# A change to a kernel

A Trainium2 kernel in raw Bass. Each change is traced through the code before it is run; then its result is given, and at the end why.

## The inputs

From the reference program:

~~~python
D_MODEL = 1024
BATCH = 1
SEQ = 512
DEPTH = 2
GRID_W = 64
CTX_LEN = 256
HEAD_DIM = 64
N_HEADS_TOTAL = D_MODEL // HEAD_DIM
A_HEADS = N_HEADS_TOTAL // 2
A_KV_HEADS = A_HEADS // 4
A_REP = A_HEADS // A_KV_HEADS
B_HEADS = N_HEADS_TOTAL // 4
C_HEADS = N_HEADS_TOTAL // 4
DIFF_DIM = HEAD_DIM // 2
WIN_H_MAX = 8
WIN_W = 16
Q_BLOCK = 128
FFN_DIM = ((8 * D_MODEL // 3 + 127) // 128) * 128
ROPE_THETA = 10000.0
EPS = 1e-6
IN_SIZES = (A_HEADS * HEAD_DIM, A_KV_HEADS * HEAD_DIM, A_KV_HEADS * HEAD_DIM,
            B_HEADS * HEAD_DIM, B_HEADS * HEAD_DIM, B_HEADS * HEAD_DIM,
            C_HEADS * HEAD_DIM, C_HEADS * HEAD_DIM, C_HEADS * HEAD_DIM)
IN_COLS = A_HEADS * HEAD_DIM + 2 * A_KV_HEADS * HEAD_DIM + 3 * B_HEADS * HEAD_DIM + 3 * C_HEADS * HEAD_DIM
CHUNK = 64
QBLOCK = 128
MIX_WIDTH = D_MODEL
CONV_WIDTH = MIX_WIDTH // 4
CONV_K = 3
ATT_WIDTH = (MIX_WIDTH - CONV_WIDTH) // 2
DSA_HEADS = ATT_WIDTH // HEAD_DIM
ROPE_DIM = HEAD_DIM // 4
def setup_inputs(seed=0):
    out = dict(first_inputs(seed))
    for name, value in second_inputs(seed + 1).items():
        if name != "x":
            out[name + "_2"] = value
    return out
def setup_inputs(seed=0):
    import zlib
    import numpy as np
    out = dict(_drawn_inputs(seed))
    spreads = {}
    factors = {'b_ada': 3.048,
     'g_norm1': 8.0,
     'gq_a': 8.0,
     'gk_a': 8.0,
     'gq_b': 8.0,
     'gk_b': 8.0,
     'rpb_b': 8.0,
     'gq_c': 8.0,
     'gk_c': 8.0,
     'lambda_q1': 8.0,
     'lambda_k1': 8.0,
     'lambda_q2': 8.0,
     'lambda_k2': 6.825,
     'g_subln': 21.672,
     'g_norm2': 8.0,
     'conv_b': 8.0,
     'rel_bias_2': 3.241}
    for name, (base, spread) in spreads.items():
        noise = np.random.default_rng([zlib.crc32(name.encode()), seed]).standard_normal(out[name].shape)
        drawn = base * np.exp(spread * noise) if base else spread * noise
        out[name] = __import__('jax').numpy.asarray(drawn.astype(out[name].dtype))
    for name, factor in factors.items():
        out[name] = (out[name] * factor).astype(out[name].dtype)
    return out
~~~

## The kernel

This version passes the check below. Parts that the changes do not touch are left out, as marked.

~~~python
import math
from contextlib import ExitStack
import numpy as np
import concourse.bass as bass
from concourse import mybir
F32 = mybir.dt.float32
F32R = mybir.dt.float32r
I32 = mybir.dt.int32
ALU = mybir.AluOpType
ACT = mybir.ActivationFunctionType
AX = mybir.AxisListType
P = 128
D = 1024
KT = D // P
SEQ = 512
CTX = 256
MEM = 256
DEPTH = 2
GRID_W = 64
# ... lines 20 to 23 left out
FT = FFN // P
# ... lines 25 to 33 left out
NRAW = 3
NSPLIT = 3
# ... lines 36 to 38 left out
    half = dim // 2
    inv = (10000.0 ** (-np.arange(0, half, 2, dtype=np.float32) / half)).astype(np.float32)
    t = np.arange(SEQ)
    row, col = (t // GRID_W).astype(np.float32), (t % GRID_W).astype(np.float32)
# ... lines 43 to 45 left out
def constant_arrays():
    i = np.arange(P)
    eye = (i[:, None] == i[None, :]).astype(np.float32)
    mean = np.full((P, P), 1.0 / D, np.float32)
    blk64 = (i[:, None] // 64 == i[None, :] // 64).astype(np.float32)
    blk32 = (i[:, None] // 32 == i[None, :] // 32).astype(np.float32)
    pair = np.zeros((P, P), np.float32)
    pair[i[::2] + 1, i[::2]] = -1.0
    pair[i[::2], i[::2] + 1] = 1.0
    half_d = np.zeros((P, P), np.float32)
    freq = np.zeros((P, 2), np.float32)
    half_i = np.zeros((P, P), np.float32)
    for mat, period, half, c in ((half_d, 64, 8, 0), (half_i, 32, 4, 1)):
# ... lines 59 to 64 left out
    q = np.arange(P) % 64
    start = np.clip(q - WIN_W // 2, 0, GRID_W - WIN_W)
    kc = np.arange(GRID_W)
# ... lines 68 to 74 stand in the diff
def param_columns():
# ... lines 76 to 83 left out
PCOL, NPARAM = param_columns()
NGRP = -(-NPARAM // P)
GAINS = ("gq_a", "gk_a", "gq_b", "gk_b", "gq_c", "gk_c", "g_subln")
# ... lines 87 to 115 left out
            add(("mix_in", l), "w_in_2", l, 0, KT, tile["pieces"])
# ... lines 117 to 124 left out
        for step in ffn_steps(GROUPS_2, 1):
# ... lines 126 to 132 left out
ADA_FIRST = 4
# ... lines 134 to 144 left out
TOKENS = {"x": SEQ, "c": CTX}
# ... lines 146 to 179 left out
    before = [m for m in range(j) if m % 2 == j % 2 and ("blk" in tiles[m] or is_value(tiles[m]))]
# ... lines 181 to 194 left out
INDEX_FIRST, CONV_STEP = 5, 17
# ... lines 196 to 203 left out
def build(nc, A, out, counts):
# ... lines 205 to 210 left out
    def mark(name, key, by=1):
        totals[name] = totals.get(name, 0) + by
        assert (name, key) not in marked, (name, key)
        marked.add((name, key))
        counts[name, key] = totals[name]
        return sems[name], by
    def at(name, key):
        if strict:
            return sems[name], counts[name, key]
        return sems[name], counts.get((name, key), 1)
    marked = set()
    strict = bool(counts)
    with ctx:
        def sb(name, shape, dt=F32, where=ctx):
            return where.enter_context(nc.sbuf_tensor(name, shape, dt))
        XT = sb("x_t", [P, KT, SEQ])
        CT = sb("ctx_t", [P, KT, CTX])
        HH = sb("h_hi", [P, KT, SEQ], F32R)
        HL = sb("h_lo", [P, KT, SEQ], F32R)
        RAW = sb("w_raw", [P, NRAW, KT, P])
        WH = sb("w_hi", [P, NSPLIT, KT, P], F32R)
        WL = sb("w_lo", [P, NSPLIT, KT, P], F32R)
# ... lines 233 to 239 stand in the diff
        SILU = sb("silu_c", [P, KT, 2])
        SILUS = sb("silu_split", [P, KT, 4], F32R)
        SEL = sb("sum_split", [4, 2])
        HG = sb("head_gain", [P, 2, len(GAINS)])
        LAM = sb("lam", [P, 2, 4])
        RELC = sb("rel_const", [P, 12])
# ... lines 246 to 252 left out
        IW = sb("idx_weights", [P, 4, 8])
# ... lines 254 to 269 stand in the diff
        def prm_range(name, i, n):
            c = PCOL[name][0] + i
            return PRM[:, :, :].rearrange("p g c -> p (g c)")[:, c:c + n]
        ph = ExitStack()
        XN = sb("x_nat", [P, 6, D], where=ph)
        PROWS = sb("param_rows", [P, NGRP, P], where=ph)
        RPBR, RELR = RSTD[0:120, 0:P], RSTD[0:12, P:SEQ]
        WA = sb("w_ada_first", [P, 4, KT, 4 * P], where=ph)
# ... lines 278 to 280 left out
        QK = sb("qk_t", [P, 13, SEQ + CTX], where=ph)
# ... lines 282 to 285 left out
        AROW = sb("ada_rows", [4, 4 * P], where=ph)
# ... lines 287 to 297 left out
        TBK = sb("rel_bias_t", [P, 6, 256], where=ph)
        DMASK = sb("sel_mask", [P, 4, SEQ], where=ph)
# ... lines 300 to 314 left out
        ph = ExitStack()
# ... lines 316 to 328 stand in the diff
                     "rot_done", "rope_step", "scores_done", "bias_step", "neg_max", "exp_done", "mix_step", "sum_recip", "recip_turned", "recip_copied",
# ... lines 330 to 351 left out
        def wide(slot):
# ... lines 353 to 363 stand in the diff
                            sp.dma_start(to, view).then_inc(*mark("rows_in", (name, a), 16))
                for i, name in enumerate(("lambda_q1", "lambda_k1", "lambda_q2", "lambda_k2")):
                    for l in range(DEPTH):
                        sp.dma_start(LAMV[:, l, i, :], A[name][l:l + 1, :].broadcast_to([P, 32])).then_inc(
# ... lines 368 to 376 stand in the diff
                        sp.wait_ge(*at("first_lo", 4 * ADA_FIRST - 1))
                    else:
                        sp.wait_ge(*at("h_hi", (("n1", "c", l), 0)))
                if n < 4:
                    sp.dma_start(ROPE[:, n, :], A["const_rope"][:, n, :]).then_inc(*mark("rope_in", (l, n), 16))
                    return
                if (l, n) == (0, 4):
                    sp.wait_ge(*at("pad_written", "rpb"))
                part, h = (n - 4) // B_HEADS, (n - 4) % B_HEADS
                row = (l * B_HEADS + h) * 15 + 1 - part
                sp.dma_start(TB[64 * part:64 * part + 64, h, :, :],
                             bass.AP(RPB_PAD.tensor, row * 64 * P + 63, [[P - 1, 64], [64 * P, 14], [1, 64]])).then_inc(
                                 *mark("tab_in", ("win", l) if n == 11 else (l, n), 16))
# ... lines 390 to 408 stand in the diff
                    src = pieces[0][2]
                    w = A[name][layer, :, src:src + P]
                    for half in range(2):
                        sp.dma_start(RAW[64 * half:64 * half + 64, c % NRAW, 0:4, :],
                                     w[256 * half:256 * half + 256, :].rearrange("(k p) n -> p k n", p=64)).then_inc(
# ... lines 414 to 417 left out
                if name == "w_ada":
                    src = pieces[0][2]
# ... lines 420 to 431 left out
        def tok(S):
            return TOK[:, RMS.index(S), 0:TOKENS[S[1]] // P]
        LN_MEAN, LN_VAR, LN_STD, LN_SHIFT = (TOK[:, len(RMS) + i, :] for i in range(4))
        def rms_bank(S):
# ... lines 436 to 443 stand in the diff
            return S[0] in ("ln2", "ln3") and k % 4 != 3
# ... lines 445 to 601 left out
        def _(pool):
# ... lines 603 to 607 left out
            for c, (name, _, _, nk, _) in enumerate(CHUNKS):
                if c in norms:
                    S = norms[c]
                    for k in range(KT):
                        if lo_on_pool(S, k):
                            pool.wait_ge(*at("h_hi", (S, k)))
                            nc.gpsimd.tensor_tensor(HL[:, k, :], XT[:, k, :], HH[:, k, :].bitcast(F32),
# ... lines 615 to 623 stand in the diff
            def stage_end():
# ... lines 625 to 635 left out
            def weights(c):
                w = (WH[:, c % NSPLIT], WL[:, c % NSPLIT])
                pe.wait_ge(*at("w_lo", c))
                return w
            def tile_t(c, out_ap, acts, T, nk=KT, normed=None):
                w = weights(c)
# ... lines 642 to 653 stand in the diff
                                             IDENT)
# ... lines 655 to 661 stand in the diff
                for t in range(column.shape[1]):
                    m = pe.matmul(PS[:, bank, t * P:(t + 1) * P], column[:, t:t + 1].broadcast_to([P, P]), IDENT, start=True,
                                  stop=True)
# ... lines 665 to 677 stand in the diff
                    pe.wait_ge(*at("v_copied" if is_value(tiles[p]) else "blk_std", (S, p)))
            def turn_values(S, j, T):
                for t in range(T // P):
                    m = pe.transpose(PS[:, 4 + j % 2, t * P:(t + 1) * P], SQ[j % 2][:, t * P:(t + 1) * P], IDENT)
                m.then_inc(*mark("v_turned", (S, j)))
            def ada_product(out_ap, hi, lo, j):
                for k in range(2):
                    for n, w in enumerate((hi, lo)):
                        m = pe.matmul(out_ap, SILUS[:, 2 * j + k, :], w[:, k, :], start=(j == 0 and k == 0 and n == 0),
                                      stop=(j == 3 and k == 1 and n == 1))
                return m
# ... lines 689 to 697 left out
            def ada_turn(rows, out):
                for n in range(4):
                    m = pe.matmul(out(n), rows[:, n * P:(n + 1) * P], SEL[:, :], start=True, stop=True)
                return m
# ... lines 702 to 858 left out
            def layer_norm(S, mem_tiles=None):
# ... lines 860 to 865 left out
                tok_sum(RSTD, 4, b + 3, 4).then_inc(*mark("stat_done", S))
# ... lines 867 to 870 left out
                pe.wait_ge(*at("tok_mean", S))
# ... lines 872 to 910 stand in the diff
                    attend(attention_plan_1(s, l))
                    stage_end()
                    out_proj(("out", s, l), IDS["out", s, l], TOKENS[s])
                    rms_stat(("n2", s, l))
# ... lines 915 to 921 stand in the diff
                        before_last=turn_mem if l == DEPTH - 1 else None)
                    if l + 1 < DEPTH:
                        rms_stat(("n1", s, l + 1))
# ... lines 925 to 930 stand in the diff
                            pe.wait_ge(*at("rope_step", (("mix_in", l), 2, "sum")))
                            pe.wait_ge(*at("v_copied", (("mix_in", l), 3)))
# ... lines 933 to 938 left out
                project(("mix_in", l), mixer_tiles(), IDS["mix_in", l], SEQ, {0: HALF_D, 2: HALF_I},
                        ("ln3", l - 1) if l else None, logits)
# ... lines 941 to 979 left out
        def _(act):
# ... lines 981 to 985 left out
            def split(c):
                nk = KT if CHUNKS[c][0] == "w_ada" else CHUNKS[c][3]
                act.wait_ge(*at(f"w_loaded{c % NRAW}", c))
                if c >= NSPLIT:
                    act.wait_ge(*at("w_used", c - NSPLIT))
                nc.scalar.activation(WH[:, c % NSPLIT, 0:nk, :], RAW[:, c % NRAW, 0:nk, :], ACT.Copy).then_inc(
                    *mark("w_hi", c))
# ... lines 993 to 1006 stand in the diff
                warmed.append(n)
                nc.scalar.activation(WARM[:, n:n + 1], EPSC[:, 0:1], ACT.Sqrt)
            def square(S, tile, k, ready):
                act.wait_ge(*ready)
                if k >= 4:
                    act.wait_ge(*at("sum_step", (S, max(k - 4, 1))))
                nc.scalar.activation(SQ4[k % 4][:, 0:tile.shape[1]], tile, ACT.Square).then_inc(*mark("sq_ready", (S, k)))
            def rms_std(S):
                act.wait_ge(*at("stat_done", S))
                nc.scalar.activation(tok(S), rms_sums(S), ACT.Sqrt, bias=EPSC[:, 0:1]).then_inc(
                    *mark("tok_std", S))
# ... lines 1018 to 1034 left out
                                act.wait_ge(*at("v_turned" if is_value(tiles[p]) else "blk_done", (S, p)))
# ... lines 1036 to 1196 left out
            def layer_norm(S, cs=None, evict=None):
# ... lines 1198 to 1205 left out
                for k in range(KT):
# ... lines 1207 to 1210 left out
                    nc.scalar.activation(XT[:, k, :], XT[:, k, :], ACT.Identity, bias=prm(name + "_b_2", S[1] * KT + k),
                                         scale=prm(name + "_g_2", S[1] * KT + k)).then_inc(*mark("x_ready", (S, k)))
                    if S != ("ln3", DEPTH - 1):
                        act.wait_ge(*at("x_ready", (S, k)))
                        nc.scalar.activation(HH[:, k, :], XT[:, k, :], ACT.Copy).then_inc(*mark("h_hi", (S, k)))
            act.dma_start(PACK[:, :], A["const_pack"]).then_inc(*mark("consts_in", "pack", 16))
            act.wait_ge(*at("zeroed", "prows"))
            pieces = [piece for name in FIRST_ROWS for piece in row_pieces(name)]
            for n, (a, to, view) in enumerate(pieces):
# ... lines 1220 to 1269 stand in the diff
                    out_proj(("out", s, l), IDS["out", s, l], TOKENS[s], XT if s == "x" else CT, rms=("n2", s, l))
# ... lines 1271 to 1281 left out
            for l in range(DEPTH):
                if l == 0:
                    act.dma_start(POSI[:, :], A["positions_2"][0:1, :].broadcast_to([P, SEQ])).then_inc(
                        *mark("tab_in", ("pos", l), 16))
# ... lines 1286 to 1293 stand in the diff
                        nc.scalar.activation(ROPE2[:, i, :], ROPE2[:, i, :], ACT.Sin).then_inc(*mark("trig_act", (l, i)))
# ... lines 1295 to 1306 left out
                project(("mix_in", l), mixer_tiles(), IDS["mix_in", l], SEQ, QK2, 0, beside)
# ... lines 1308 to 1348 left out
        def _(dve):
# ... lines 1350 to 1354 left out
            def own(name, key, ins):
                ins.then_inc(*mark(name, key))
                dve.wait_ge(*at(name, key))
            def lo(name, key, out_ap, full, hi):
                nc.vector.tensor_tensor(out_ap, full, hi.bitcast(F32), ALU.subtract).then_inc(*mark(name, key))
            def add_square(S, k, T, total):
                if k == 0:
                    return
                for m in ((0, 1) if k == 1 else (k,)):
                    dve.wait_ge(*at("sq_ready", (S, m)))
                own("sum_step", (S, "total" if k == KT - 1 else k), nc.vector.tensor_tensor(
                    total[:, 0:T], SQ4[0][:, 0:T] if k == 1 else total[:, 0:T], SQ4[k % 4][:, 0:T], ALU.add))
# ... lines 1367 to 1379 stand in the diff
                for k in range(KT + 1):
# ... lines 1381 to 1420 left out
                        own("rope_step", (S, j, "cos"), nc.vector.tensor_tensor(q, q, tables[:, t["rope"], 0:T], ALU.mult))
                        nc.vector.tensor_tensor(q, q, r, ALU.add).then_inc(*mark("rope_step", (S, j, "sum")))
# ... lines 1423 to 1455 left out
                own("sum_step", ((ln, "mean"), "total" if k == KT - 1 else k), nc.vector.tensor_tensor(
                    ACC[:, :], x[:, 0, :] if k == 1 else ACC[:, :], x[:, k, :], ALU.add))
                if k == KT - 1:
                    add_square((ln, "var"), k, T, RSTD)
            def out_proj(S, cs, T, x, gate, rms=None, ln=None):
                for n in range(KT):
                    residual(S, n, cs[n], PS[:, lin_bank(n), 0:T], n, T, x, gate(n), ALPHA)
                    beside_residual(S, n, n, T, x, rms, ln)
            def attend(att):
                S, steps, turns, groups, PTt = att["S"], att["steps"], att["turns"], att["groups"], att["PT"]
# ... lines 1466 to 1471 stand in the diff
                            ps = scores(att, i, lane)
# ... lines 1473 to 1483 left out
                                    own("bias_step", (S, i, lane, n), nc.vector.tensor_tensor_reduce(
                                        ps[:, a:b], ps[:, a:b], bias, 1.0, TAKEN, ALU.add, ALU.max, BMAX[:, c:c + 1]))
# ... lines 1486 to 1648 left out
            nc.vector.tensor_copy(PRM[:, 0, :], PS[:, 6, 0:P]).then_inc(*mark("param_step", "first_rows"))
            nc.vector.tensor_copy(PRM[:, PCOL["c"][0] // P, c0:c0 + 16], PS[:, 6, P + c0:P + c0 + 16]).then_inc(
                *mark("turned_taken", "first_rows"))
            dve.wait_ge(*at("consts_in", "pack"))
# ... lines 1653 to 1663 stand in the diff
                for l in range(DEPTH):
                    v = LAMV[:, l, :, :].rearrange("p (a b) d -> p a b d", b=2)
                    own("param_step", ("lam_prod", l),
                        nc.vector.tensor_tensor(prod[:, l], v[:, :, 0, :], v[:, :, 1, :], ALU.mult))
                    nc.vector.tensor_reduce(LAM[:, l, 2:4], prod[:, l], AX.X, ALU.add).then_inc(
                        *mark("param_step", "lam_sum" if l else ("lam_sum", l)))
            def lam_ends():
                dve.wait_ge(*at("param_act", "lam_exp"))
                for l in range(DEPTH):
                    lam_init = 0.8 - 0.6 * math.exp(-0.3 * l)
                    own("param_step", ("lam_diff", l), nc.vector.tensor_tensor(LAM[:, l, 3:4], LAM[:, l, 1:2],
                                                                              LAM[:, l, 0:1], ALU.subtract))
                    own("param_step", ("neg_lam", l), nc.vector.tensor_scalar(LAM[:, l, 2:3], LAM[:, l, 3:4], -lam_init,
                                                                             None, ALU.add))
                    nc.vector.tensor_scalar(HG[:, l, 6:7], prm("gains", l * len(GAINS) + 6), 1.0 - lam_init, None,
                                            ALU.mult).then_inc(*mark("param_step", ("g_sub", l)))
# ... lines 1680 to 1683 left out
            def gain_mod(l, a, b):
                for w, name in enumerate(("g_norm1", "g_norm2")):
                    if not a <= 8 + 24 * w < b:
                        continue
                    for s in range(2):
# ... lines 1689 to 1716 stand in the diff
                                                    ALU.add).then_inc(*mark("bias_step", ("window", l, h)))
                        dve.wait_ge(*at("rope_in", (l, 3)))
# ... lines 1719 to 1723 left out
                for s in streams(l):
# ... lines 1725 to 1731 left out
                    out_proj(("out", s, l), IDS["out", s, l], TOKENS[s], CT if si else XT,
# ... lines 1733 to 1739 stand in the diff
                    norm(("n2", s, l), x, TOKENS[s], lambda k: GMOD[:, l, 1, si, k:k + 1],
                         lambda k: MOD[:, l, 24 + k, si:si + 1])
                    ffn(("ffn", s, l), IDS["ffn", s, l], TOKENS[s], l, GROUPS_1, 2, x,
                        lambda k: MOD[:, l, 40 + k, si:si + 1], rms=("n1", s, l + 1) if l + 1 < DEPTH else None,
                        first="x" if l == DEPTH - 1 else None, before_last=turn_mem if l == DEPTH - 1 else None)
                    stage_end()
            for l in range(DEPTH):
# ... lines 1747 to 1774 left out
                def beside(step):
# ... lines 1776 to 1781 left out
                    for n in index_logits(step):
# ... lines 1783 to 1792 left out
                        if h == 7:
                            last = DMASK[:, t, t * P:nk]
                            own("idx_step", (l, t, "causal"), nc.vector.tensor_tensor(last, last, CAUSAL, ALU.add))
                    if index_rounds(step) is not None:
# ... lines 1797 to 1800 left out
                            own("idx_step", (l, t, r, "out"), nc.vector.match_replace(sc, TOP8[:, :], sc, TAKEN))
# ... lines 1802 to 1814 stand in the diff
                    own("trig_step", (l, "float"), nc.vector.tensor_copy(TMP[0], POSI[:, :]))
                    angles((2, 3))
                project(("mix_in", l), mixer_tiles(), IDS["mix_in", l], SEQ, QK2, 0, ROPE2,
                        lambda t: DV[:, :, :] if t["kind"] == "dv" else VN2[:, :, t["col"]:t["col"] + P], beside)
# ... lines 1819 to 1864 left out
~~~

## The check

Each version is built for the chip and then run in the instruction-level simulator with its race detector on. The run must end, and the outputs must be finite and agree with the reference within bounds. A version can fail by a data race, a semaphore race, a deadlock, NaN or inf, wrong values, a read of memory that it has not written, or a refusal by the build. The simulator fills memory that was never written with NaN and refuses most reads of bytes that still belong to an earlier tile.

## Change 1, to the kernel above

~~~diff
--- before.py
+++ after.py
@@ -68,7 +68,8 @@
     inside = (kc[None, :] >= start[:, None]) & (kc[None, :] < start[:, None] + WIN_W)
     window = np.where(inside, 0.0, NEG).astype(np.float32)
     causal = np.where(i[None, :] // CHUNK <= i[:, None] // CHUNK, 0.0, NEG).astype(np.float32)
-    pack = np.concatenate([eye, mean, blk64, blk32, pair, half_d, half_i, causal, window, freq], axis=1)
+    head = np.tile(np.array([0.125, 1.0, 0.125, 1.0, 32.0 ** -0.5, 1.0], np.float32), (P, 1))
+    pack = np.concatenate([eye, eye[::-1], blk64, blk32, pair, half_d, half_i, causal, window, freq, head, mean[:, :1]], axis=1)
     ca, sa = axial_tables(64)
     cc, sc = axial_tables(32)
     return {"const_pack": pack, "const_rope": np.stack([ca, sa, cc, sc], axis=1)}
@@ -233,7 +234,7 @@
         ACC = sb("acc", [P, SEQ])
         RSTD = sb("rstd", [P, SEQ])
         WORK = sb("work", [P, 4 * 768])
-        PACK = sb("const_sb", [P, 8 * P + 64 + 2])
+        PACK = sb("const_sb", [P, 8 * P + 64 + 2 + 6 + 1])
         PRM = sb("params", [P, NGRP, P])
         MOD = sb("mod", [P, DEPTH, 48, 2])
         GMOD = sb("gain_mod", [P, DEPTH, 2, 2, KT])
@@ -254,16 +255,18 @@
         TOK = sb("tok_stats", [P, 11, 4])
         WARM = sb("table_warm", [P, 16])
         PS = ctx.enter_context(nc.psum_tensor("psum", [P, 8, 512], F32))
-        IDENT, MEAN, BLK64, BLK32, PAIR, HALF_D, HALF_I, CAUSAL = (PACK[:, i * P:(i + 1) * P] for i in range(8))
+        IDENT, FLIP, BLK64, BLK32, PAIR, HALF_D, HALF_I, CAUSAL = (PACK[:, i * P:(i + 1) * P] for i in range(8))
         WINDOW = PACK[:, 8 * P:8 * P + 64]
         FREQ = PACK[:, 8 * P + 64:8 * P + 66]
+        HEAD_SCALE = PACK[:, 8 * P + 66:8 * P + 72]
+        MEAN = PACK[:, 8 * P + 72:8 * P + 73]
         BLK = (BLK64, BLK32)
         SQ = [WORK[:, 512 * i:512 * i + 512] for i in range(2)]
         TMP = [WORK[:, 1024 + 512 * i:1536 + 512 * i] for i in range(2)]
         SQ4 = SQ + TMP
         MEMN = WORK[:, 0:2 * D].rearrange("p (i c) -> p i c", i=2)
         PROBS = {width: [WORK[:, width * i:width * (i + 1)] for i in range(4 * 768 // width)] for width in (512, 768)}
-        TMP_ROWS = [WORK[0:4, 512 * b:512 * b + 512] for b in range(ADA_FIRST)]
+        FIRST_ROW = WORK[0:4, 2048 + 3 * P:2048 + 7 * P]
         def prm(name, i):
             c = PCOL[name][0] + i
             return PRM[:, c // P, c % P:c % P + 1]
@@ -316,13 +319,13 @@
         OUTS = sb("out_nat", [P, 4, D], where=ph)
         ph.close()
         RPB_PAD = nc.dram_tensor("rpb_pad", (120, 64, P), F32).ap()
-        REL_PAD = nc.dram_tensor("rel_pad", (12, P, 384), F32).ap()
+        REL_PAD = nc.dram_tensor("rel_pad", (12, 384), F32).ap()
         for i in range(NRAW):
             sem(f"w_loaded{i}")
         for i in range(4):
             sem(f"ada_in{i}")
         for name in ("w_hi", "w_lo", "w_used", "stage_end", "consts_in", "lam_in", "rows_in", "first_rows_in", "x_in", "ctx_in", "mem_in",
-                     "bias_in", "rel_in", "rope_in", "tab_in", "bias2_in", "pad_written", "rel_written", "sq_summed", "zeroed", "x_ready", "ada_ready", "first_hi", "first_lo", "first_used", "ada_rows", "ada_turned", "ada_taken", "v_turned", "mem_hi_made", "mem_lo_made", "turned", "turned_taken", "param_step", "param_act",
+                     "bias_in", "rel_in", "rope_in", "tab_in", "bias2_in", "pad_written", "rel_written", "rel_flipped", "zeroed", "x_ready", "first_turned", "first_hi", "first_lo", "first_used", "ada_rows", "ada_turned", "ada_taken", "v_turned", "mem_hi_made", "mem_lo_made", "turned", "turned_taken", "param_step", "param_act",
                      "ada_done", "sq_ready", "sum_step", "stat_done", "tok_step", "tok_var", "tok_std", "tok_rstd", "tok_mean", "rstd_spread", "mean_spread",
                      "shift_done", "shifted", "norm_step", "norm_mid", "h_hi", "h_lo", "h_lo_pool",
                      "lin_done", "raw_copied", "raw_squared", "v_copied", "blk_done", "blk_std", "qk_step",
@@ -353,11 +356,21 @@
             return slot.rearrange("p k c -> p (k c)").rearrange("p (k n) -> p k n", n=4 * P)
         @block.sync
         def _(sp):
+            def gain_rows():
+                for l in range(DEPTH):
+                    for i, name in enumerate(GAINS):
+                        c = PCOL["gains"][0] + l * len(GAINS) + i
+                        w = A[name].shape[1]
+                        to = PROWS[c % P:c % P + 1, c // P, :].rearrange("p (r w) -> p r w", w=w)
+                        sp.dma_start(to, A[name][l:l + 1, :].unsqueeze(1).broadcast_to([1, P // w, w])).then_inc(
+                            *mark("rows_in", (name, l), 16))
             for i in range(4):
+                if i == 3:
+                    sp.wait_ge(*at("turned", "first_rows"))
+                    gain_rows()
                 w = A["w_ada"][0, :, i * 4 * P:(i + 1) * 4 * P].rearrange("(k p) n -> p k n", p=P)
                 sp.dma_start(WA[:, i, :, :], w).then_inc(*mark(f"ada_in{i}", "first", 16))
             def rest_of_rows():
-                sp.wait_ge(*at("turned", "first_rows"))
                 for name in PCOL:
                     if name not in FIRST_ROWS + ("gains",):
                         for a, to, view in row_pieces(name):
@@ -368,9 +381,7 @@
                             *mark("lam_in", "last" if (i, l) == (3, DEPTH - 1) else (name, l), 16))
                 sp.dma_start(RELC[:, :], bass.AP(A["rel_reversed"].tensor, 0, [[0, P], [REL_SIZE, 12]]),
                              allow_slow_non_contiguous=True).then_inc(*mark("rows_in", "rel_const", 16))
-                sp.wait_ge(*at("bias_in", "rpb"))
-                sp.dma_start(RPB_PAD, RPBR[:, :].unsqueeze(1).broadcast_to([120, 64, P])).then_inc(
-                    *mark("pad_written", "rpb", 16))
+            rest_of_rows()
             def table(l, n):
                 if n == 0:
                     if l == 0:
@@ -390,19 +401,15 @@
             tables = {IDS["qkv", "c", l][0] + TABLE_LAG + n: (l, n) for l in range(DEPTH) for n in range(12)}
             rel = IDS["ffn", "x", 0]
             for c, (name, layer, k0, nk, pieces) in enumerate(CHUNKS):
-                if c == NRAW:
-                    rest_of_rows()
                 if c - 1 in tables:
                     table(*tables[c - 1])
                 if c == rel[6]:
                     sp.wait_ge(*at("zeroed", "rows"))
                     sp.dma_start(RELR[:, 127:127 + REL_SIZE], A["rel_reversed"].rearrange("l h r -> (l h) r")).then_inc(
                         *mark("rel_in", "last", 16))
-                if c in rel[20:24]:
-                    n = 3 * (c - rel[20])
+                if c == rel[20]:
                     sp.wait_ge(*at("zeroed", "rel"))
-                    sp.dma_start(REL_PAD[n:n + 3], RELR[n:n + 3, :].unsqueeze(1).broadcast_to([3, P, 384])).then_inc(
-                        *mark("rel_written", "last" if n == 9 else n, 16))
+                    sp.dma_start(REL_PAD[:, :], RELR[:, :]).then_inc(*mark("rel_written", "last", 16))
                 if c >= NRAW:
                     sp.wait_ge(*at("w_lo", c - NRAW))
                 if name == "w_out":
@@ -436,8 +443,11 @@
             return 2 if S[0] == "n1" else 6
         def rms_sums(S):
             if S[0] == "n1" and S[2] == 0:
-                return PS[:, 0:TOKENS[S[1]] // P, 8 * int(S[1] == "c")]
+                return PS[:, int(S[1] == "c"), 0:TOKENS[S[1]] // P]
             return PS[:, rms_bank(S), 0:TOKENS[S[1]] // P]
+        FIRST_TURNS = (3, 3, 3, 3, 4, 5)
+        def first_squares(n):
+            return [(("n1", "xc"[m // KT], 0), m % KT) for m in (2 * n - 12, 2 * n - 11) if 0 <= m < 2 * KT]
         def ln_bank(S):
             return 0 if S[0] == "ln3" else 4
         def lo_on_pool(S, k):
@@ -615,9 +625,11 @@
                                                     ALU.subtract).then_inc(*mark("h_lo_pool", (S, k)))
                 nk = KT if name == "w_ada" else nk
                 pool.wait_ge(*at("w_hi", c))
-                nc.gpsimd.tensor_tensor(WL[:, c % NSPLIT, 0:nk, :], RAW[:, c % NRAW, 0:nk, :],
-                                        WH[:, c % NSPLIT, 0:nk, :].bitcast(F32), ALU.subtract).then_inc(
-                                            *mark("w_lo", c))
+                step = 2 if name in ("w_in", "w_in_2") else nk
+                for k in range(0, nk, step):
+                    m = nc.gpsimd.tensor_tensor(WL[:, c % NSPLIT, k:k + step, :], RAW[:, c % NRAW, k:k + step, :],
+                                                WH[:, c % NSPLIT, k:k + step, :].bitcast(F32), ALU.subtract)
+                m.then_inc(*mark("w_lo", c))
         @block.tensor
         def _(pe):
             stage = [0]
@@ -642,12 +654,12 @@
                 product(out_ap, lambda a, k: w[a][:, k, :], lambda b, k: acts[b][:, k, 0:T], nk, normed).then_inc(
                     *mark("w_used", c))
             H = (HH, HL)
-            def turn_in(S, n):
-                for i in range(n):
+            def turn_in(S, ns):
+                for i in ns:
                     for half in range(2):
-                        b = (2 * i + half) % 8
-                        if 2 * i + half >= 8:
-                            pe.wait_ge(*at("turned_taken", (S, 2 * i + half - 8)))
+                        b = (2 * i + half) % 4
+                        if 2 * i + half >= 4:
+                            pe.wait_ge(*at("turned_taken", (S, 2 * i + half - 4)))
                         rows = MEMN if S == "mem" else XN
                         for k in range(4):
                             m = pe.transpose(PS[:, b, k * P:(k + 1) * P], rows[:, i, (4 * half + k) * P:(4 * half + k + 1) * P],
@@ -655,7 +667,7 @@
                         m.then_inc(*mark("turned", (S, 2 * i + half)))
             def tok_sum(sums, n, bank, col):
                 for t in range(n):
-                    m = pe.matmul(PS[:, bank, col + t:col + t + 1], sums[:, t * P:(t + 1) * P], MEAN[:, 0:1], start=True,
+                    m = pe.matmul(PS[:, bank, col + t:col + t + 1], sums[:, t * P:(t + 1) * P], MEAN, start=True,
                                   stop=True)
                 return m
             def tok_rows(bank, column):
@@ -665,13 +677,17 @@
                 return m
             def rms_stat(S):
                 pe.wait_ge(*at("sum_step", (S, "total")))
-                tok_sum(ACC, TOKENS[S[1]] // P, rms_bank(S), 0).then_inc(*mark("stat_done", S))
+                bank = rms_bank(S)
+                if S[0] == "n1" and S[2] == 0:
+                    bank = int(S[1] == "c")
+                    pe.wait_ge(*at("turned_taken", ("in", 11)))
+                tok_sum(ACC, TOKENS[S[1]] // P, bank, 0).then_inc(*mark("stat_done", S))
             def spread(S):
                 pe.wait_ge(*at("tok_rstd", S))
                 tok_rows(7, tok(S)).then_inc(*mark("rstd_spread", S))
             def ln_shift(ln, S):
                 pe.wait_ge(*at("resid", (S, 0 if ln[0] != "ln3" else KT * (len(GROUPS_2) - 1))))
-                pe.matmul(PS[:, ln_bank(ln) + 2, :], MEAN, XT[:, 0, :], start=True, stop=True).then_inc(*mark("shift_done", ln))
+                pe.matmul(PS[:, ln_bank(ln) + 2, :], MEAN.broadcast_to([P, P]), XT[:, 0, :], start=True, stop=True).then_inc(*mark("shift_done", ln))
             def aux_bank_free(S, tiles, j):
                 p = aux_before(tiles, j)
                 if p is not None:
@@ -872,39 +888,40 @@
                 tok_rows(b + 1, LN_SHIFT).then_inc(*mark("mean_spread", S))
                 if mem_tiles is not None:
                     mem_tiles([2, 3])
+            def first_turn(b):
+                pe.wait_ge(*at("ada_rows", (0, b)))
+                ada_turn(FIRST_ROW, lambda n: PS[:, 4, 8 * b + 2 * n:8 * b + 2 * n + 2]).then_inc(*mark("first_turned", b))
             pe.wait_ge(*at("consts_in", "pack"))
             pe.wait_ge(*at("first_rows_in", "last"))
             pe.wait_ge(*at("zeroed", "prows"))
             pe.transpose(PS[:, 6, 0:P], PROWS[:, 0, :], IDENT)
             pe.transpose(PS[:, 6, P:2 * P], PROWS[:, PCOL["c"][0] // P, :], IDENT).then_inc(*mark("turned", "first_rows"))
-            pe.wait_ge(*at("x_in", "last"))
-            pe.wait_ge(*at("ctx_in", "last"))
             pe.wait_ge(*at("turned_taken", "first_rows"))
-            turn_in("in", 6)
-            pe.wait_ge(*at("turned_taken", ("in", 11)))
             pe.wait_ge(*at("param_step", "silu_lo"))
             for n in range(4 * ADA_FIRST):
                 pe.wait_ge(*at("first_lo", n))
-                ada_product(PS[0:4, 4 + n // 4, :], wide(WH[:, n % NSPLIT]), wide(WL[:, n % NSPLIT]), n % 4).then_inc(
-                    *mark("first_used", n))
-                S, k = ("n1", "xc"[n // KT], 0), n % KT
-                pe.wait_ge(*at("sq_ready", (S, k)))
-                for t in range(TOKENS[S[1]] // P):
-                    m = pe.matmul(PS[:, t, 8 * (n // KT):8 * (n // KT) + 1], SQ4[k % 4][:, t * P:(t + 1) * P], MEAN[:, 0:1], start=k == 0,
-                                  stop=k == KT - 1)
-                m.then_inc(*(mark("stat_done", S) if k == KT - 1 else mark("sq_summed", (S, k))))
-            for b in range(ADA_FIRST):
-                pe.wait_ge(*at("ada_rows", (0, b)))
-                m = ada_turn(TMP_ROWS[b], lambda n: PS[:, 4, 8 * b + 2 * n:8 * b + 2 * n + 2])
-            m.then_inc(*mark("ada_ready", "first"))
-            pe.wait_ge(*at("rows_in", "rel_const"))
-            pe.wait_ge(*at("first_rows_in", "gains"))
-            for g in range(1, NGRP):
-                m = pe.transpose(PS[:, 5, (g - 1) * P:g * P], PROWS[:, g, :], IDENT)
-            m.then_inc(*mark("turned", "params"))
+                r = (n + 2) % NSPLIT
+                ada_product(PS[0:4, 4 + n // 4, :], wide(WH[:, r]), wide(WL[:, r]), n % 4).then_inc(*mark("first_used", n))
+                for i, after in enumerate(FIRST_TURNS):
+                    if after == n:
+                        pe.wait_ge(*(at("x_in", 3) if i < 4 else at("ctx_in", 5)))
+                        turn_in("in", [i])
+                for S, k in first_squares(n - 1):
+                    if k == KT - 1:
+                        rms_stat(S)
+                if n % 4 == 1 and n > 4:
+                    first_turn(n // 4 - 1)
+            first_turn(ADA_FIRST - 1)
+            def late_params():
+                pe.wait_ge(*at("rows_in", "rel_const"))
+                for g in range(1, NGRP):
+                    m = pe.transpose(PS[:, 6, (g - 1) * P:g * P], PROWS[:, g, :], IDENT)
+                m.then_inc(*mark("turned", "params"))
             for l in range(DEPTH):
                 for s in ("c", "x"):
                     spread(("n1", s, l))
+                    if (s, l) == ("c", 0):
+                        late_params()
                     project(("qkv", s, l), qkv_tiles(s, l), IDS["qkv", s, l], TOKENS[s], {0: PAIR, 2: PAIR}, ("n1", s, l))
                     stage_end()
                 for s in streams(l):
@@ -915,7 +932,7 @@
                     stage_end()
                 def turn_mem():
                     pe.wait_ge(*at("mem_in", "last"))
-                    turn_in("mem", 2)
+                    turn_in("mem", range(2))
                 for s in streams(l):
                     spread(("n2", s, l))
                     ffn(("ffn", s, l), IDS["ffn", s, l], TOKENS[s], GROUPS_1, 2, ("n2", s, l),
@@ -925,6 +942,15 @@
                     stage_end()
             for l in range(DEPTH):
                 def logits(step):
+                    if CONV_STEP - 4 <= step < CONV_STEP - 1:
+                        pair = step - CONV_STEP + 4
+                        if pair == 0:
+                            pe.wait_ge(*at("bias2_in", (l, 5)))
+                            pe.wait_ge(*at("rope_step", (("mix_in", l), 7, "sin")))
+                        if pair == 2:
+                            pe.wait_ge(*at("bias_step", ("rel", l, 0)))
+                        pe.matmul(PS[:, 6 + pair % 2, :], FLIP, TBK[:, 2 * pair:2 * pair + 2, :], start=True, stop=True).then_inc(
+                            *mark("rel_flipped", (l, pair)))
                     for n in index_logits(step):
                         t, h = INDEX_STEPS[n]
                         if n == 0:
@@ -993,14 +1019,6 @@
             def split_ahead(c):
                 if c + AHEAD < len(CHUNKS):
                     split(c + AHEAD)
-            def gain_rows():
-                for l in range(DEPTH):
-                    for i, name in enumerate(GAINS):
-                        c = PCOL["gains"][0] + l * len(GAINS) + i
-                        w = A[name].shape[1]
-                        to = PROWS[c % P:c % P + 1, c // P, :].rearrange("p (r w) -> p r w", w=w)
-                        act.dma_start(to, A[name][l:l + 1, :].unsqueeze(1).broadcast_to([1, P // w, w])).then_inc(
-                            *mark("first_rows_in", "gains" if (l, i) == (DEPTH - 1, len(GAINS) - 1) else (name, l), 16))
             warmed = []
             def warm_sqrt():
                 n = len(warmed)
@@ -1220,50 +1238,55 @@
                 act.dma_start(to, view).then_inc(*mark("first_rows_in", "last" if n == len(pieces) - 1 else a, 16))
             for i in range(6):
                 src = A["x"][0, i * P:(i + 1) * P, :] if i < 4 else A["ctx"][0, (i - 4) * P:(i - 3) * P, :]
-                act.dma_start(XN[:, i, :], src).then_inc(*mark("x_in" if i < 4 else "ctx_in", "last" if i in (3, 5) else i, 16))
+                act.dma_start(XN[:, i, :], src).then_inc(*mark("x_in" if i < 4 else "ctx_in", i, 16))
             act.wait_ge(*at("zeroed", "rpb"))
             act.dma_start(RPBR[:, 48:79], A["rpb_b"].rearrange("l h a b -> (l h a) b")).then_inc(*mark("bias_in", "rpb", 16))
-            act.wait_ge(*at("turned", "first_rows"))
-            gain_rows()
             act.wait_ge(*at("turned_taken", "first_rows"))
             c0 = PCOL["c"][0] % P
             silu_in = PRM[:, PCOL["c"][0] // P, c0:c0 + 16].rearrange("p (s k) -> p k s", s=2)
             nc.scalar.activation(SILU[:, :, :], silu_in, ACT.Silu).then_inc(*mark("param_act", "silu"))
             act.wait_ge(*at("param_act", "silu"))
             nc.scalar.activation(SILUS[:, :, 0:2], SILU[:, :, :], ACT.Copy).then_inc(*mark("param_act", "silu_hi"))
+            def first_row(b):
+                act.wait_ge(*at("first_used", 4 * b + 3))
+                if b:
+                    act.wait_ge(*at("first_turned", b - 1))
+                nc.scalar.activation(FIRST_ROW, PS[0:4, 4 + b, :], ACT.Copy).then_inc(*mark("ada_rows", (0, b)))
             for n in range(4 * ADA_FIRST):
-                S, k = ("n1", "xc"[n // KT], 0), n % KT
-                if k == 0:
-                    act.wait_ge(*at("turned_taken", ("in", 11 if n else 7)))
-                if n >= 4:
-                    before = ("n1", "xc"[(n - 4) // KT], 0)
-                    act.wait_ge(*(at("stat_done", before) if (n - 4) % KT == KT - 1 else
-                                  at("sq_summed", (before, (n - 4) % KT))))
-                T = TOKENS[S[1]]
-                nc.scalar.activation(SQ4[k % 4][:, 0:T], (XT, CT)[n // KT][:, k, 0:T], ACT.Square).then_inc(
-                    *mark("sq_ready", (S, k)))
                 if n % 4 == 0:
                     act.wait_ge(*at(f"ada_in{n // 4}", "first"))
                 if n >= NSPLIT:
                     act.wait_ge(*at("first_used", n - NSPLIT))
-                nc.scalar.activation(wide(WH[:, n % NSPLIT]), WA[:, n // 4, n % 4 * 2:n % 4 * 2 + 2, :], ACT.Copy).then_inc(
+                nc.scalar.activation(wide(WH[:, (n + 2) % NSPLIT]), WA[:, n // 4, n % 4 * 2:n % 4 * 2 + 2, :], ACT.Copy).then_inc(
                     *mark("first_hi", n))
-            act.wait_ge(*at("stat_done", ("n1", "c", 0)))
-            for b in range(ADA_FIRST):
-                act.wait_ge(*at("first_used", 4 * b + 3))
-                nc.scalar.activation(TMP_ROWS[b], PS[0:4, 4 + b, :], ACT.Copy).then_inc(*mark("ada_rows", (0, b)))
-            rms_std(("n1", "c", 0))
-            rms_std(("n1", "x", 0))
+                if n == 4:
+                    act.wait_ge(*at("bias_in", "rpb"))
+                    act.dma_start(RPB_PAD, RPBR[:, :].unsqueeze(1).broadcast_to([120, 64, P])).then_inc(
+                        *mark("pad_written", "rpb", 16))
+                for S, k in first_squares(n):
+                    if S[1] == "c" and k < 4:
+                        m = KT - 4 + k
+                        act.wait_ge(*at("sum_step", (("n1", "x", 0), m if m < KT - 1 else "total")))
+                    T = TOKENS[S[1]]
+                    square(S, (XT if S[1] == "x" else CT)[:, k, 0:T], k, at("turned_taken", ("in", 7 if S[1] == "x" else 11)))
+                if n % 4 == 1 and n > 4:
+                    first_row(n // 4 - 1)
+                if n == 4 * ADA_FIRST - 2:
+                    rms_std(("n1", "x", 0))
+                    rms_std(("n1", "c", 0))
             for c in range(AHEAD):
+                act.wait_ge(*at("first_used", 4 * ADA_FIRST - NSPLIT + c))
                 split(c)
-            act.wait_ge(*at("param_step", "lam_sum"))
-            nc.scalar.activation(LAM[:, :, 0:2], LAM[:, :, 2:4], ACT.Exp).then_inc(*mark("param_act", "lam_exp"))
+            first_row(ADA_FIRST - 1)
             for l in range(DEPTH):
                 for s in ("c", "x"):
                     T, x = TOKENS[s], XT if s == "x" else CT
                     norm(("n1", s, l), T, lambda k: MOD[:, l, k, int(s == "c"):int(s == "c") + 1])
                     project(("qkv", s, l), qkv_tiles(s, l), IDS["qkv", s, l], TOKENS[s], QK, SEQ if s == "c" else 0)
                     stage_end()
+                if l == 0:
+                    act.wait_ge(*at("param_step", "lam_sum"))
+                    nc.scalar.activation(LAM[:, :, 0:2], LAM[:, :, 2:4], ACT.Exp).then_inc(*mark("param_act", "lam_exp"))
                 for s in streams(l):
                     attend(attention_plan_1(s, l))
                     stage_end()
@@ -1286,8 +1309,7 @@
                 if l == 0:
                     act.wait_ge(*at("rel_written", "last"))
                 for h in range(6):
-                    act.dma_start(TBK[:, h, :], bass.AP(REL_PAD.tensor, (l * 6 + h) * P * 384 + 127, [[383, P], [1, 256]])
-                                  ).then_inc(*mark("bias2_in", (l, h), 16))
+                    act.dma_start(TBK[:, h, :], bass.AP(REL_PAD.tensor, (l * 6 + h) * 384, [[1, P], [1, 256]])).then_inc(*mark("bias2_in", (l, h), 16))
                 def sines(tables):
                     for i in tables:
                         act.wait_ge(*at("trig_step", (l, i, "max")))
@@ -1367,13 +1389,13 @@
             def rms_rstd(S):
                 dve.wait_ge(*at("tok_std", S))
                 nc.vector.reciprocal(tok(S), tok(S)).then_inc(*mark("tok_rstd", S))
-            def turn_in(S, n, dst):
-                for i in range(n):
+            def turn_in(S, ns, dst):
+                for i in ns:
                     for half in range(2):
                         dve.wait_ge(*at("turned", (S, 2 * i + half)))
                         d, t = dst(i)
                         nc.vector.tensor_copy(d[:, 4 * half:4 * half + 4, t * P:(t + 1) * P],
-                                              PS[:, (2 * i + half) % 8, :].rearrange("p (k c) -> p k c", c=P)).then_inc(
+                                              PS[:, (2 * i + half) % 4, :].rearrange("p (k c) -> p k c", c=P)).then_inc(
                                                   *mark("turned_taken", (S, 2 * i + half)))
             def norm(S, src, T, gain, bias):
                 dve.wait_ge(*at("rstd_spread", S))
@@ -1466,6 +1488,8 @@
                 prob = att["prob"]
                 w = att["nt"] * P
                 for i in range(len(steps) + 5):
+                    if S == ("att", "x", 0) and i == 2:
+                        lam_ends()
                     if i < len(steps):
                         st = steps[i]
                         for lane in range(2):
@@ -1653,11 +1677,11 @@
             own("param_step", "sel", nc.vector.tensor_tensor(SEL[:, :], IDENT[0:4, 0:2], IDENT[0:4, 2:4], ALU.add))
             def late_params():
                 dve.wait_ge(*at("turned", "params"))
-                own("param_step", "prm", nc.vector.tensor_copy(PRM[:, 1:NGRP, :], PS[:, 5, 0:(NGRP - 1) * P].rearrange(
+                own("param_step", "prm", nc.vector.tensor_copy(PRM[:, 1:NGRP, :], PS[:, 6, 0:(NGRP - 1) * P].rearrange(
                     "p (g c) -> p g c", c=P)))
-                for i, scale in enumerate((0.125, 1.0, 0.125, 1.0, 32.0 ** -0.5, 1.0)):
-                    src = prm_range("gains", 0, 2 * len(GAINS)).rearrange("p (l i) -> p l i", i=len(GAINS))[:, :, i]
-                    nc.vector.tensor_scalar(HG[:, :, i], src, scale, None, ALU.mult).then_inc(*mark("param_step", ("hg", i)))
+                src = prm_range("gains", 0, 2 * len(GAINS)).rearrange("p (l i) -> p l i", i=len(GAINS))[:, :, 0:6]
+                own("param_step", "hg", nc.vector.tensor_tensor(
+                    HG[:, :, 0:6], src, HEAD_SCALE.unsqueeze(1).broadcast_to([P, 2, 6]), ALU.mult))
             def lam_sums():
                 prod = WORK[:, 2048 + 2 * P:2048 + 3 * P].rearrange("p (l a d) -> p l a d", l=2, a=2)
                 dve.wait_ge(*at("lam_in", "last"))
@@ -1689,28 +1713,35 @@
                         nc.vector.scalar_tensor_tensor(GMOD[:, l, w, s, :], MOD[:, l, 8 + 24 * w:16 + 24 * w, s], 1.0,
                                                        prm_range(name, l * KT, KT), ALU.add, ALU.mult).then_inc(
                                                            *mark("param_step", ("gmod", l, w, s)))
-            turn_in("in", 6, lambda i: (XT, i) if i < 4 else (CT, i - 4))
             dve.wait_ge(*at("param_act", "silu_hi"))
             lo("param_step", "silu_lo", SILUS[:, :, 2:4], SILU[:, :, :], SILUS[:, :, 0:2])
             for n in range(4 * ADA_FIRST):
                 dve.wait_ge(*at("first_hi", n))
-                lo("first_lo", n, wide(WL[:, n % NSPLIT]), WA[:, n // 4, n % 4 * 2:n % 4 * 2 + 2, :], wide(WH[:, n % NSPLIT]))
-            lam_sums()
-            dve.wait_ge(*at("ada_ready", "first"))
+                r = (n + 2) % NSPLIT
+                lo("first_lo", n, wide(WL[:, r]), WA[:, n // 4, n % 4 * 2:n % 4 * 2 + 2, :], wide(WH[:, r]))
+                for i, after in enumerate(FIRST_TURNS):
+                    if after == n:
+                        turn_in("in", [i], lambda i: (XT, i) if i < 4 else (CT, i - 4))
+                for S, k in first_squares(n):
+                    if S[1] == "c" and k == 1:
+                        dve.wait_ge(*at("stat_done", ("n1", "x", 0)))
+                    add_square(S, k, TOKENS[S[1]], ACC)
+            rms_rstd(("n1", "x", 0))
+            rms_rstd(("n1", "c", 0))
+            dve.wait_ge(*at("first_turned", ADA_FIRST - 1))
             own("param_step", ("mod", 0), take_mod(0, 0, 4 * ADA_FIRST, PS[:, 4, 0:8 * ADA_FIRST]))
             gain_mod(0, 0, 4 * ADA_FIRST)
-            late_params()
-            rms_rstd(("n1", "c", 0))
-            rms_rstd(("n1", "x", 0))
+            dve.wait_ge(*at("param_step", ("gmod", 0, 0, 1)))
             for l in range(DEPTH):
                 for s in ("c", "x"):
                     si = int(s == "c")
                     x = CT if si else XT
                     norm(("n1", s, l), x, TOKENS[s], lambda k: GMOD[:, l, 0, si, k:k + 1],
                          lambda k: MOD[:, l, k, si:si + 1])
+                    if (s, l) == ("c", 0):
+                        late_params()
+                        lam_sums()
                     if not si:
-                        if l == 0:
-                            lam_ends()
                         dve.wait_ge(*at("tab_in", ("win", l)))
                         for h in range(B_HEADS):
                             nc.vector.tensor_tensor(TB[:, h], TB[:, h], WINDOW.unsqueeze(1).broadcast_to([P, 14, 64]),
@@ -1733,7 +1764,7 @@
                              lambda k: MOD[:, l, 16 + k, si:si + 1], rms=("n2", s, l))
                     stage_end()
                 def turn_mem():
-                    turn_in("mem", 2, lambda i: (CT, i))
+                    turn_in("mem", range(2), lambda i: (CT, i))
                 for s in streams(l):
                     si = int(s == "c")
                     x = CT if si else XT
@@ -1802,13 +1833,18 @@
                         if r == TOPK // 8 - 1:
                             own("idx_step", (l, t, "mask"), nc.vector.tensor_scalar(sc, sc, TAKEN / 2, NEG, ALU.is_gt,
                                                                                    ALU.mult))
+                    if CONV_STEP - 3 <= step < CONV_STEP:
+                        pair = step - CONV_STEP + 3
+                        ps = PS[:, 6 + pair % 2, :].rearrange("p (h c) -> p h c", h=2)
+                        dve.wait_ge(*at("rel_flipped", (l, pair)))
+                        nc.vector.tensor_copy(TBK[:, 2 * pair:2 * pair + 2, 0:P], ps[:, :, 0:P]).then_inc(
+                            *mark("bias_step", ("rel_low", l, pair)))
+                        nc.vector.tensor_tensor(TBK[:, 2 * pair:2 * pair + 2, P:2 * P], ps[:, :, P:2 * P],
+                                                CAUSAL.unsqueeze(1).broadcast_to([P, 2, P]), ALU.add).then_inc(
+                                                    *mark("bias_step", ("rel", l, pair)))
                     if step == CONV_STEP:
                         short_conv()
                     if step == CONV_STEP + 2:
-                        dve.wait_ge(*at("bias2_in", (l, 5)))
-                        for h in range(6):
-                            nc.vector.tensor_tensor(TBK[:, h, P:2 * P], TBK[:, h, P:2 * P], CAUSAL, ALU.add).then_inc(
-                                *mark("bias_step", ("causal", l, h)))
                         nc.vector.tensor_copy(DMASK[:, 0, 0:P], CAUSAL).then_inc(*mark("bias_step", ("first", l)))
                 if l == 0:
                     dve.wait_ge(*at("tab_in", ("pos", l)))
~~~

### Trace

1. Hunks in order.
 - `pack`: the full `mean` block gives way to `eye[::-1]`; six `head` columns and one mean column are appended. `PACK` becomes 8·128+64+2+6+1 = 1097 columns.
 - `MEAN` is now [P,1]; `FLIP` and `HEAD_SCALE` are new; `FIRST_ROW` replaces four `TMP_ROWS`.
 - `REL_PAD` shrinks to (12, 384); semaphores `rel_flipped` and `first_turned` replace `sq_summed` and `ada_ready`.
 - SP: `gain_rows` before `ada_in3`, `rest_of_rows` next; the `RPB_PAD` write goes to ACT; one `REL_PAD` DMA.
 - Pool: `w_in` chunks split in four, one increment.
 - PE, ACT, DVE start: transposes, squares, sums and row turns interleave with 16 ada steps; slots are `(n+2)%3`.
 - `late_params`, `lam_sums`, `lam_exp`, `lam_ends` move later; parameters use bank 6.
 - Rel bias: DMA in reversed order, flipped by PE through banks 6 and 7 at steps 13 to 15, taken by DVE at 14 to 16.

2. Constants. Eight 128-wide blocks, 64, 2, 6, 1: the slices `66:72` and `72:73` match the concatenation. `HEAD_SCALE.unsqueeze(1).broadcast_to([P, 2, 6])` matches `HG[:, :, 0:6]`, and the order equals the removed tuple. `MEAN.broadcast_to([P, P])` as a stationary operand has the form `tok_rows` already uses.

3. SP rows. `rows_in` is fed by one queue: gains, rows, `rel_const`. `late_params` waits the total, so completion order does not matter. The removed wait on `("turned","first_rows")` now sits before `gain_rows`, ahead of every row write. PE had waited `("zeroed","prows")` before that mark, so zeros precede data.

4. `x_in` keys 0..3 count to 64 and `ctx_in` 4, 5 to 32. PE waits `at("x_in", 3)` = 64 and `at("ctx_in", 5)` = 32: both full totals.

5. Does the slot rotation hand over properly? n=0 uses slot 2, n=1 slot 0, n=13, 14, 15 use 0, 1, 2. Chunk c takes slot c and waits `first_used` 13+c. Pool's `WL` write follows `w_hi`, hence the same wait. The rewrite at n waits `first_used` n−3, the same slot.

6. Banks at the start. Turns use 0 to 3, products 4 to 7. The fifth turn block returns to bank 0 after `turned_taken` −4; at n=3 both PE and DVE turn i=0..3, so this advances. First rows used bank 6 and PE waits `turned_taken` before products. `first_turn(b)` writes bank 4 columns 8b..8b+7 after `ada_rows` b; bank 4's product was copied by `first_row(0)`. `rms_stat` puts x in bank 0, c in bank 1, after `("in", 11)` is taken.

7. Squares. `first_squares(6)` is x 0,1; 9 is x 6,7; 10 is c 0,1; 13 is c 6,7. `SQ4[0]` at x k=4 waits `sum_step` 1, which read slots 0 and 1; c k=0 waits x sum 4; c k=3 waits x "total". `ACC` is overwritten for c at k=1 only after `stat_done` x. All reuse is ordered.

8. Could the three loops deadlock?
 - DVE n=10 issues `first_lo` 10 and then waits `stat_done` x. PE n=10 needs `first_lo` 10, then x "total" from DVE n=9.
 - PE n=9 waits `ada_rows` 1, which ACT gives at n=9 after squares needing DVE n=7.
 - ACT n=12 needs c sum 1 from DVE n=10, now reachable.
 - PE n=13 waits `ada_rows` 2 from ACT n=13, whose squares need DVE n=11.
 - ACT n=14 emits `first_hi` 14 before `rms_std`; PE n=14 then sends c's statistic.
 - Last: `first_row(3)` needs `first_used` 15 and `first_turned` 2, both already reachable. No cycle.

9. `FIRST_ROW` is WORK 2432..2943; `SQ4` ends at 2047; lam's `prod` is 2304..2431. They are disjoint. Row reuse waits `first_turned` b−1.

10. Phase memory: `PROWS` is now read after `spread(("n1","c",0))`. XN takes 24,576 bytes and PROWS follows, so `QK` (13·768·4 = 39,936 bytes), first printed tile of the next phase, covers both. QK writes follow `w_used` of a PE product issued after `late_params`; the Trainium skill's TensorE page says matmuls complete in program order. `ROPE` loads wait `first_lo` 15; their address is left out.

11. Bank 6 after `late_params`: DVE reads it after `norm`, in front of `project`. The later bank 6 user in `project` is on lines left out; `turn_values` shows 4 and 5 for aux work, and a rotation product would follow DVE's own step. No printed line shows a conflict.

12. GMOD read: the waits in old `late_params` are gone, but `dve.wait_ge(*at("param_step", ("gmod", 0, 0, 1)))` replaces them. `own("hg")` and the first-layer `mod` wait cover the others.

13. Lam chain: `lam_sums` precedes the first project on DVE; ACT's exp follows both projects and precedes attention; `lam_ends` waits `lam_exp` at i=2 of x's attention. Would another stream need lambda first? `streams(l)` and the reader are left out, so no fault can be shown. `late_params` precedes its use of gains.

14. Rel bias values. Old: partition p, column c took index 127−p+c. New DMA: index p+c, at most 382 of 384. FLIP maps row m to 127−m, giving 127−m+c: equal. Two heads of 256 fill one 512-column bank.

15. Flip order. Pair 0 waits `bias2_in` 5 and tile 7's `sin`; pair 1 is bank 7; pair 2 returns to bank 6 after `("rel", l, 0)`, whose count covers `rel_low` 0 too. DVE waits `rel_flipped` before overwriting TBK that PE read. DVE step 14 precedes what PE step 15 asks for. CAUSAL goes only to columns 128..255, as before. The index logits' banks are left out.

16. Pool split: four subtractions, only the last increments `w_lo`. Is the last increment enough? The Trainium skill's GPSIMD page has each core take instruction N+1 after finishing its share of N, and completion needs all eight cores' writes drained; the earlier three shares are therefore done. The parts read no other part's output.

17. `RPB_PAD` on ACT at n=4 waits `bias_in`, and SP still waits `pad_written`; RSTD's next printed writer is the layer-norm sum, far later.

18. Forecast: a pass. The riskiest new access is the flip through banks 6 and 7, closed by `at("rope_step", (("mix_in", l), 7, "sin"))` and `("rel", l, 0)`; after it come the late `PROWS` read and Pool's single increment. Hidden bank use leaves a data race as the main residual.

Verdict before the run: it passes the check (chance of passing: 70 in 100).

### Result

The version passed the check.

## Why change 1 passed

A near version failed with a data race:

~~~text
RaceCondition: Single-core race (core 0)
READ(gain_mod) without proper synchronization with prior op WRITE(gain_mod) which is DVE instruction #55, but this READ is only synchronized with DVE instructions through #53.
Prior Instruction I-30254 : DVE TensorScalarPtr out=[dt.float32@gain_mod_set+8:[[64, 128], [1, 8]]] in=[dt.float32@mod_set+17:[[192, 128], [2, 8]], 1, dt.float32@params_set+96:[[640, 128], [1, 8]]] op0=AluOpType.add reverse0=False op1=AluOpType.mult reverse1=False apply_transpose=False is_tensor_scalar_addr=False is_scalar_tensor_tensor=True is_tensor_tensor_scan=False negate_second_output=False  update:S[param_step]++1
[cut]
~~~

From that version to this one:

~~~diff
--- before.py
+++ after.py
@@ -916,5 +916,5 @@
                 pe.wait_ge(*at("rows_in", "rel_const"))
                 for g in range(1, NGRP):
-                    m = pe.transpose(PS[:, 5, (g - 1) * P:g * P], PROWS[:, g, :], IDENT)
+                    m = pe.transpose(PS[:, 6, (g - 1) * P:g * P], PROWS[:, g, :], IDENT)
                 m.then_inc(*mark("turned", "params"))
             for l in range(DEPTH):
@@ -1678,9 +1678,9 @@
             def late_params():
                 dve.wait_ge(*at("turned", "params"))
-                own("param_step", "prm", nc.vector.tensor_copy(PRM[:, 1:NGRP, :], PS[:, 5, 0:(NGRP - 1) * P].rearrange(
+                own("param_step", "prm", nc.vector.tensor_copy(PRM[:, 1:NGRP, :], PS[:, 6, 0:(NGRP - 1) * P].rearrange(
                     "p (g c) -> p g c", c=P)))
                 src = prm_range("gains", 0, 2 * len(GAINS)).rearrange("p (l i) -> p l i", i=len(GAINS))[:, :, 0:6]
-                nc.vector.tensor_tensor(HG[:, :, 0:6], src, HEAD_SCALE.unsqueeze(1).broadcast_to([P, 2, 6]),
-                                        ALU.mult).then_inc(*mark("param_step", "hg"))
+                own("param_step", "hg", nc.vector.tensor_tensor(
+                    HG[:, :, 0:6], src, HEAD_SCALE.unsqueeze(1).broadcast_to([P, 2, 6]), ALU.mult))
             def lam_sums():
                 prod = WORK[:, 2048 + 2 * P:2048 + 3 * P].rearrange("p (l a d) -> p l a d", l=2, a=2)
@@ -1732,4 +1732,5 @@
             own("param_step", ("mod", 0), take_mod(0, 0, 4 * ADA_FIRST, PS[:, 4, 0:8 * ADA_FIRST]))
             gain_mod(0, 0, 4 * ADA_FIRST)
+            dve.wait_ge(*at("param_step", ("gmod", 0, 0, 1)))
             for l in range(DEPTH):
                 for s in ("c", "x"):
~~~

The weakest place is `GMOD` on DVE. `gain_mod(0, 0, 16)` takes only `w` = 0 and writes `GMOD[:, 0, 0, 0, :]`, then `GMOD[:, 0, 0, 1, :]`; each write only increments `param_step`.

The earlier kernel ran `late_params()` next. Its `own("param_step", "prm", ...)` waited for a later count on that semaphore, so the gains were complete before `norm` read them. The change moves `late_params()` behind the `c` norm, and that cover goes with it.

The replacement is `dve.wait_ge(*at("param_step", ("gmod", 0, 0, 1)))`. Its count belongs to the second write and includes the first.

The near version lacks that line. The message names the write `gain_mod_set+8`, eight elements long, which is `("gmod", 0, 0, 1)`, DVE instruction #55. The read was synchronized only through #53. The reader is likely the `c` norm, since the printed part of the message does not name it.

The rule comes from the message and the Trainium skill's VectorE page: program order and the pipeline drain do not make a same-engine read after write safe, and a per-partition scalar operand can be read stale. A simulator pass does not establish the chip's behaviour.

The trace in hindsight. The forecast was right. Step 12 decided it: it saw that the waits of `late_params` had left the place before `norm`, and named the added `gmod` wait. Step 18 instead ranks the FLIP banks as riskiest; the near run failed on `gain_mod`.

Step 17 is false in "RSTD's next printed writer is the layer-norm sum": the `rel_in` DMA into `RELR[:, 127:127+REL_SIZE]` writes `RSTD` earlier, from column 255 on. `RPBR` is columns 0 to 127, so the conclusion stands.

Steps 10, 11, 13 and 15 left doubts on unprinted lines: the phase layout, bank 6 in `project`, the order of `streams(l)` and the index logits' banks. The pass settles these for the simulator only.

To carry over. When a block that waits on its own results is moved later, list the earlier same-engine writes that its semaphore count also covered, and check that each reader left in front of it has a wait of its own.
